# A change to a kernel

A Trainium2 kernel in raw Bass. Each change is traced through the code before it is run; then its result is given, and at the end why.

## The inputs

From the reference program:

~~~python
D_MODEL = 1024
BATCH = 1
SEQ = 256
DEPTH = 2
MEM_LEN = 256
N_EVEN = (DEPTH + 1) // 2
N_ODD = DEPTH // 2
D_FF = 2816
NORM_EPS = 1e-6
ATTN_BLOCK = 128
RET_HEADS = 4
RET_DK = 128
RET_DV = 128
RET_CHUNK = 128
RET_ROPE_BASE = 10000.0
SSM_HEADS = 8
SSM_HEAD_DIM = 64
SSM_D_INNER = SSM_HEADS * SSM_HEAD_DIM
SSM_D_STATE = 64
SSM_GROUPS = 2
SSM_CONV = 4
SSM_CHUNK = 128
SSM_CONV_DIM = SSM_D_INNER + 2 * SSM_GROUPS * SSM_D_STATE
EVEN_SPLITS = (RET_HEADS * RET_DK, RET_HEADS * RET_DK, RET_HEADS * RET_DV, RET_HEADS * RET_DV, SSM_D_INNER, SSM_CONV_DIM, SSM_HEADS)
EVEN_IN = sum(EVEN_SPLITS)
EVEN_MIX = RET_HEADS * RET_DV + SSM_D_INNER
NSA_HEADS = 8
NSA_KV_HEADS = 2
NSA_HEAD_DIM = 64
NSA_CMP_BLOCK = 32
NSA_CMP_STRIDE = 16
NSA_CMP_HIDDEN = 256
NSA_SEL_BLOCK = 64
NSA_TOPN = 16
NSA_WINDOW = 512
NSA_SEL_QBLOCK = 64
NSA_FORCE_SCORE = 1e6
SWA_HEADS = 8
SWA_KV_HEADS = 2
SWA_HEAD_DIM = 64
SWA_WINDOW = 128
ODD_IN = sum(ODD_SPLITS)
XATTN_HEADS = 4
~~~

The reference program's inputs, by name, type and shape:

~~~text
x: float32 [1, 256, 1024]
mem: float32 [1, 256, 1024]
norm_w: float32 [2, 4, 1024]
final_norm_w: float32 [1024]
mem_norm_w: float32 [1024]
ffn_w_gate: float32 [2, 2, 1024, 2816]
ffn_w_up: float32 [2, 2, 1024, 2816]
ffn_w_down: float32 [2, 2, 2816, 1024]
xattn_wq: float32 [2, 1024, 1024]
xattn_wkv: float32 [2, 1024, 2048]
xattn_wo: float32 [2, 1024, 1024]
even_w_in: float32 [1, 1024, 3336]
even_w_out: float32 [1, 1024, 1024]
ssm_conv_w: float32 [1, 4, 768]
ssm_conv_b: float32 [1, 768]
ssm_dt_bias: float32 [1, 8]
ssm_a_log: float32 [1, 8]
ssm_d: float32 [1, 8]
ssm_norm_w: float32 [1, 512]
odd_w_in: float32 [1, 1024, 2072]
odd_w_out: float32 [1, 1024, 1024]
nsa_cmp_pe: float32 [1, 2, 32, 64]
nsa_cmp_w1: float32 [1, 2, 2048, 256]
nsa_cmp_w2: float32 [1, 2, 256, 64]
swa_sinks: float32 [1, 8]
~~~

## The kernel

This version passes the check below. Parts that the changes do not touch are left out, as marked.

~~~python
from contextlib import ExitStack
import numpy as np
import concourse.bass as bass
from concourse import mybir
F32 = mybir.dt.float32
F32R = mybir.dt.float32r
BF16 = mybir.dt.bfloat16
ALU = mybir.AluOpType
ACT = mybir.ActivationFunctionType
AX = mybir.AxisListType
P = 128
SEQ, MEM, D = 256, 256, 1024
TT = SEQ // P
KT = D // P
DFF = 2816
CW = 256
FJ = DFF // CW
CHUNK = KT * CW
EPS = 1e-6
RING = 3
BIG = 1e30
RET_H, DK = 4, 128
# ... lines 23 to 26 left out
HD, NH = 64, 8
N_CMP, CMP_STRIDE, CMP_BLK = 15, 16, 32
# ... lines 29 to 57 left out
    scale = DK ** -0.5
# ... lines 59 to 78 left out
FFN_CHUNKS = 3 * FJ
# ... lines 80 to 88 left out
    for layer in range(2):
# ... lines 90 to 112 left out
def build(nc, d, out):
    at, n_chunks = chunk_plan()
    ctx = ExitStack()
    with ctx:
        def sb(name, shape, dt=F32):
            return ctx.enter_context(nc.sbuf_tensor(name, shape, dt))
        def sem(name):
            return ctx.enter_context(nc.semaphore(name))
        ps = ctx.enter_context(nc.psum_tensor("ps", [P, 8, 512], F32))
        x = sb("x", [P, TT, D])
        xn = sb("xn", [P, TT, D])
        hT = sb("hT", [P, KT, 2, SEQ], F32R)
        hT_hi, hT_lo = hT[:, :, 0, :], hT[:, :, 1, :]
        memT_hi = sb("memT_hi", [P, KT, MEM], F32R)
        memT_lo = sb("memT_lo", [P, KT, MEM], F32R)
        raw = sb("raw", [P, RING, CHUNK])
        w_hi = sb("w_hi", [P, RING, CHUNK], F32R)
        w_lo = sb("w_lo", [P, RING, CHUNK], F32R)
        xk = sb("xk", [P, KT, MEM])
        xv = sb("xv", [P, TT, D])
        norm_w = sb("norm_w_rows", [P, D])
        consts = sb("consts", [P, CONST_W])
        masks_f = xk[:, 0:3, :].rearrange("p a b -> p (a b)")
        masks = sb("masks", [P, MASK_W], BF16)
        msum = sb("msum", [P, 4])
# ... lines 138 to 143 stand in the diff
        small_w_lo = sb("small_w_lo", [P, SMALL_W], F32R)
        conv_w = sb("conv_w", [P, CONV_W, XT])
        conv_b = sb("conv_b", [P, XT])
        head_rows = sb("head_rows", [P, 4, SSM_H])
# ... lines 148 to 154 left out
        def part(at_, shape):
            size = int(np.prod(shape))
            assert at_ + size <= ARENA, (at_, shape)
            v = arena[:, at_:at_ + size]
            if len(shape) == 1:
                return v
            names = "abcde"[:len(shape)]
            sizes = {k: s for k, s in zip(names[1:], shape[1:])}
            return v.rearrange(f"p ({' '.join(names)}) -> p {' '.join(names)}", **sizes)
# ... lines 164 to 174 left out
        ident = const("ident")
        mem_rows = xv[:, :, :]
        raw_in = [sem(f"raw_in{i}") for i in range(RING)]
        hi_done = sem("hi_done")
        lo_done = sem("lo_done")
        chunks_used = sem("chunks_used")
        small_in = sem("small_in")
        x_in = [sem(f"x_in{t}") for t in range(TT)]
        ident_in = sem("ident_in")
        mem_in = sem("mem_in")
        norm_w_in = sem("norm_w_in")
        out_sent = sem("out_sent")
        consts_made = sem("consts_made")
        small_w_set = sem("small_w_set")
        row_done = sem("row_done")
        smalls_split = sem("smalls_split")
        neg_half_set = sem("neg_half_set")
        sq_done = sem("sq_done")
        rstd_done = sem("rstd_done")
        xn_done = sem("xn_done")
        transposed = sem("transposed")
# ... lines 196 to 202 stand in the diff
        gu_hi_done = sem("gu_hi_done")
        gu_done = sem("gu_done")
        oT_hi_done = sem("oT_hi_done")
        oT_done = sem("oT_done")
        kv_read = sem("kv_read")
        act_step, dve_step, pool_step = sem("act_step"), sem("dve_step"), sem("pool_step")
# ... lines 209 to 218 stand in the diff
            kind = name[0]
            if kind == "even":
# ... lines 221 to 238 left out
            if kind == "wq":
                return [(("k", CW), w_view(d["xattn_wq"][layer][:, i * CW:(i + 1) * CW]))]
            src = d["xattn_wo"][layer] if kind == "wo" else d["even_w_out" if layer == 0 else "odd_w_out"][0]
            return [(("k", D), src[2 * P * i:2 * P * (i + 1), :].rearrange("(k p) c -> p k c", p=P))]
# ... lines 243 to 248 stand in the diff
            slot = n % RING
            if n in named and named[n][0] == "odd" and named[n][1][0] == "q":
                src = raw[:, slot, :].rearrange("p (k g i c) -> p k g i c", g=2, i=2, c=HD)
                hi, lo = (w[:, slot, :].rearrange("p (k i g c) -> p k i g c", g=2, i=2, c=HD) for w in (w_hi, w_lo))
                return [(hi[:, :, i, :, :], lo[:, :, i, :, :], src[:, :, :, i, :]) for i in range(2)]
            return [(w_hi[:, slot, :], w_lo[:, slot, :], raw[:, slot, :])]
        def slot_k(n, width):
            return raw[:, n % RING, :].rearrange("p (k c) -> p k c", c=width)
        g_act = part(0, [512])
# ... lines 258 to 263 stand in the diff
            xpad = part(0, [XT, SEQ + 3])
            ld = xk[:, :, :].rearrange("p k c -> p (k c)").rearrange("p (t h s) -> p t h s", t=TT, h=SSM_H)
# ... lines 266 to 364 left out
        def small_loads():
            rows = [d["ssm_dt_bias"][0], d["ssm_a_log"][0], d["ssm_d"][0], d["swa_sinks"][0]]
            w_in = {"dt": d["even_w_in"][0][:, EVEN_IN - SSM_H:EVEN_IN], "gate": d["odd_w_in"][0][:, 1280:1304]}
            loads = [(consts[:, P:], d["consts"][:, P:]), (masks_f, d["masks"]),
                     (small_w[:, DT_AT:GATE_AT].rearrange("p (k c) -> p k c", k=KT), w_view(w_in["dt"])),
                     (small_w[:, GATE_AT:GATE_AT + KT * 3 * NH].rearrange("p (k c) -> p k c", k=KT),
                      w_view(w_in["gate"])),
                     (w2[:, 0, :, :], d["nsa_cmp_w2"][0, 0].rearrange("(t p) c -> p t c", p=P)),
                     (w2[:, 1, :, :], d["nsa_cmp_w2"][0, 1].rearrange("(t p) c -> p t c", p=P)),
                     (ssm_nw[:, :], d["ssm_norm_w"][0].partition_broadcast(P))]
            loads += [(head_rows[:, i, :], r.partition_broadcast(P)) for i, r in enumerate(rows)]
            return loads
        def strided_loads():
            loads = [(conv_b[:, :], d["ssm_conv_b"][0].rearrange("(t p) -> p t", p=P))]
            loads += [(conv_w[:, w, :], d["ssm_conv_w"][0, w].rearrange("(t p) -> p t", p=P))
                      for w in range(CONV_W)]
            loads += [(pe_pairs[:, kv, :], d["nsa_cmp_pe"][0, kv].rearrange("(i r) c -> (r c) i", r=2))
                      for kv in range(2)]
            return loads
        SMALL = 16 * (len(small_loads()) + len(strided_loads()))
        @block.sync
        def _(sp):
            def load(n, dst_view, src):
                if n >= RING:
                    sp.wait_ge(lo_done, n - RING + 1)
                sp.dma_start(dst_view, src).then_inc(raw_in[n % RING], 16)
            def named_chunks(first, last):
                for n in range(first, last):
                    if n >= RING:
                        sp.wait_ge(lo_done, n - RING + 1)
                    for (kind, arg), src in pieces_of(named[n]):
                        dst = slot_k(n, arg) if kind == "k" else slot_k(n, CW)[:, :, arg:arg + P]
                        sp.dma_start(dst, src).then_inc(raw_in[n % RING], 16)
            def ffn(layer, which, first=False):
                base = at["ffn", layer, which]
# ... lines 400 to 423 stand in the diff
            for t in range(TT):
                sp.dma_start(x[:, t, :], d["x"][0, t * P:(t + 1) * P, :]).then_inc(x_in[t], 16)
            ffn(0, 0, first=True)
            named_chunks(at["ffn", 0, 0] + FFN_CHUNKS, at["ffn", 0, 1])
            ffn(0, 1)
            named_chunks(at["ffn", 0, 1] + FFN_CHUNKS, at["ffn", 1, 0])
            ffn(1, 0)
            named_chunks(at["ffn", 1, 0] + FFN_CHUNKS, at["ffn", 1, 1])
# ... lines 432 to 438 stand in the diff
        @block.scalar
        def _(act):
            made, steps = [0], [0]
            def step(ins):
                steps[0] += 1
                ins.then_inc(act_step, 1)
                act.wait_ge(act_step, steps[0])
            def hi_upto(limit):
                for n in range(made[0], min(limit, n_chunks)):
                    act.wait_ge(raw_in[n % RING], landed(n))
                    if n >= RING:
                        act.wait_ge(chunks_used, n - RING + 1)
                    for hi, _, src in parts_of(n):
                        ins = nc.scalar.activation(hi, src, ACT.Copy)
                    ins.then_inc(hi_done, 1)
                    made[0] = n + 1
            def squares(v, src, ready, ahead=0, tiles=(0, 1)):
                for t in tiles:
                    if t:
                        hi_upto(ahead)
                    for h in range(2):
                        ready(t, h)
                        squared = ps[:, 2 * t + h, :] if v != 1 else mem_squares[:, t, h, :]
                        nc.scalar.activation(squared, src[:, t, h * 512:(h + 1) * 512], ACT.Square,
                                             scale=D ** -0.5, accum_out=msum[:, 2 * t + h:2 * t + h + 1])\
                          .then_inc(sq_done, 1)
            def evac_hi(w, dst, tiles=(0, 1)):
                for t in tiles:
# ... lines 467 to 474 stand in the diff
                    if v == 0:
# ... lines 476 to 487 stand in the diff
            def kv_chunk(layer, i):
                act.wait_ge(chunks_used, at["kv", layer, i] + 1)
                pv = ps[:, KV_BANK[layer][i], :].rearrange("p (a c) -> p a c", a=2)
                dst = xk[:, 2 * i:2 * i + 2, :] if i < 4 else xv[:, :, (i - 4) * CW:(i - 3) * CW]
                nc.scalar.activation(dst, pv, ACT.Copy).then_inc(kv_read, 1)
                hi_upto(at["kv", layer, i] + 4)
            def ffn(layer, which):
                f, base = 2 * layer + which, at["ffn", layer, which]
                def gate_out(j, used):
                    act.wait_ge(chunks_used, used)
                    if not isinstance(j, int) or j + f:
# ... lines 499 to 505 stand in the diff
                def up_out(j, used):
                    act.wait_ge(chunks_used, used)
                    if not isinstance(j, int) or j + f:
                        act.wait_ge(up_read, j + f * FJ)
                    nc.scalar.activation(up_lo, ps[:, 2:4, SEQ:], ACT.Copy).then_inc(up_copied, 1)
                def hidden(count, dst):
                    act.wait_ge(mult_done, count)
                    nc.scalar.activation(dst, gu.rearrange("p (k c) -> p k c", k=2),
                                         ACT.Copy).then_inc(gu_hi_done, 1)
                def turn(j, between=lambda c: None):
                    def split(m):
                        act.wait_ge(raw_in[m % RING], (j - 1) * 16 + landed(m))
                        act.wait_ge(chunks_used, (j - 1) * 3 + (m - RING + 1))
                        nc.scalar.activation(w_hi[:, m % RING, :], raw[:, m % RING, :], ACT.Copy).then_inc(hi_done, 1)
                    gate_out(j, j * 3 + base)
                    split(base + 2 + RING)
                    silu(j)
                    between(0)
                    up_out(j, j * 3 + (base + 1))
                    split(base + 3 + RING)
                    between(1)
                    act.wait_ge(chunks_used, j * 3 + (base + 2))
                    hidden(j + (f * FJ + 1), gu_hi)
                    split(base + 4 + RING)
# ... lines 530 to 545 stand in the diff
                silu(FJ - 1)
                up_out(FJ - 1, base + FFN_CHUNKS - 2)
                hidden((f + 1) * FJ, gu_hi_last)
# ... lines 549 to 551 left out
            def cross(layer):
                u = 4 * layer
                wq, wo = at["wq", layer, 0], at["wo", layer, 0]
# ... lines 555 to 805 left out
        def _(dve):
            made, steps, r = [0], [0], [0]
            V = nc.vector
            def step(ins):
                steps[0] += 1
                ins.then_inc(dve_step, 1)
                dve.wait_ge(dve_step, steps[0])
            def lo_upto(limit):
                for n in range(made[0], min(limit, n_chunks)):
                    dve.wait_ge(hi_done, n + 1)
                    for hi, lo, src in parts_of(n):
                        ins = V.tensor_tensor(lo, src, hi.bitcast(F32), ALU.subtract)
                    ins.then_inc(lo_done, 1)
# ... lines 819 to 855 stand in the diff
                    for h in range(2):
                        if t == 0 or h == 0:
                            dve.wait_ge(row_done, 3 * (r[0] - 1) + 2 * t + h + 1)
# ... lines 859 to 873 stand in the diff
                def product(j):
                    dve.wait_ge(silu_done, j + (f * FJ + 1))
                    dve.wait_ge(up_read, j + (f * FJ + 1))
                    if not isinstance(j, int) or j + f:
                        dve.wait_ge(gu_done, j + f * FJ)
                    V.tensor_tensor(gu, g_act, up.rearrange("p m c -> p (m c)"), ALU.mult).then_inc(mult_done, 1)
                def hidden_lo(j, hi, lo):
                    dve.wait_ge(gu_hi_done, j + (f * FJ + 1))
                    V.tensor_tensor(lo, gu.rearrange("p (k c) -> p k c", k=2), hi.bitcast(F32),
                                    ALU.subtract).then_inc(gu_done, 1)
                def turn(j, between=lambda c: None):
                    def split(m):
                        dve.wait_ge(hi_done, (j - 1) * 3 + (m + 1))
                        V.tensor_tensor(w_lo[:, m % RING, :], raw[:, m % RING, :],
                                        w_hi[:, m % RING, :].bitcast(F32), ALU.subtract).then_inc(lo_done, 1)
                    gate_sum(j)
                    split(base + 2 + RING)
                    between(0)
                    up_sum(j)
                    product(j)
                    split(base + 3 + RING)
                    between(1)
                    hidden_lo(j, gu_hi, gu_lo)
                    split(base + 4 + RING)
                    between(2)
                lo_upto(base + 3)
                gate_sum(0)
                lo_upto(base + 4)
                up_sum(0)
                product(0)
# ... lines 904 to 913 stand in the diff
                up_sum(FJ - 1)
                product(FJ - 1)
# ... lines 916 to 922 stand in the diff
                def maxima(h):
                    dve.wait_ge(xs_["s_mm"], u + h + 1)
                    V.tensor_reduce(cr.nmax[:, 2 * h:2 * h + 2], ps[:, 4 + h, :].rearrange("p (t c) -> p t c", t=2),
                                    axis=AX.X, op=ALU.max, negate=True).then_inc(xs_["nmax"], 1)
                def probabilities(h):
                    dve.wait_ge(xs_["p_exp"], 2 * (u + h + 1))
                    step(V.reciprocal(cr.fac[:, 2 * h:2 * h + 2], cr.rs[:, 2 * h:2 * h + 2]))
                    V.tensor_tensor(cr.p[:, h, :, :], cr.p[:, h, :, :],
                                    cr.fac[:, 2 * h:2 * h + 2].unsqueeze(2).to_broadcast([P, 2, MEM]),
                                    ALU.mult).then_inc(xs_["p_done"], 1)
# ... lines 933 to 936 left out
                    probabilities(h - 1)
                probabilities(XH - 1)
# ... lines 939 to 945 stand in the diff
                if i:
                    dve.wait_ge(es["rot_done"], i)
                pair = ps[:, e % 3, :].rearrange("p (t h i two) -> p t h i two", t=TT, h=2, two=2)
                cosr, sinr = const("cos", TT, 64), const("sin", TT, 64)
                for t in range(TT):
                    c, s = (v[:, t, :].unsqueeze(1).to_broadcast([P, 2, 64]) for v in (cosr, sinr))
                    for r, (which, table) in enumerate(((0, c), (1, s), (0, s), (1, c))):
                        ins = V.tensor_tensor(ev.rot[r][:, t, :, :],
                                              pair[:, t, :, :, which], table, ALU.mult)
                ins.then_inc(es["rot_read"], 1)
# ... lines 956 to 1155 left out
            def compress_in():
                dve.wait_ge(os_["pick_mm"], 1)
                for kv in range(2):
                    pairs = ps[:, 4, kv * 256:(kv + 1) * 256].rearrange("p (g n i) -> p g n i", g=2, i=8)
                    for half in range(2):
                        for g in range(2):
                            ins = V.tensor_tensor(
# ... lines 1163 to 1166 left out
                ins.then_inc(os_["xc_done"], 1)
                dve.wait_ge(os_["xc_hi_done"], 1)
                V.tensor_tensor(od.xc_lo, od.xc.rearrange("p k i g n -> p (k i g n)"), od.xc_hi.bitcast(F32),
                                ALU.subtract).then_inc(os_["xc_lo_done"], 1)
            def mem_rows_done(c):
                if c < 2:
                    norm_rows(1, tiles=(c,))
                else:
# ... lines 1175 to 1181 stand in the diff
            even()
# ... lines 1183 to 1191 stand in the diff
            odd()
# ... lines 1193 to 1199 stand in the diff
        def _(pool):
            G = nc.gpsimd
            steps = [0]
            def step(ins):
                steps[0] += 1
# ... lines 1205 to 1214 stand in the diff
                return G.tensor_tensor(dst, tmp, neg_half[:, 0:width], ALU.pow)
            def norm(v):
                for t in range(TT):
                    pool.wait_ge(sq_done, 4 * v + 2 * t + 2)
                    step(G.tensor_scalar(msq[:, t:t + 1], msum[:, 2 * t:2 * t + 1], msum[:, 2 * t + 1:2 * t + 2], EPS,
# ... lines 1220 to 1227 stand in the diff
                for i in range(4):
                    pool.wait_ge(es["rot_read"], i + 1)
                    a, b, c, e = ev.rot
                    dst = ev.q_rot if i < 2 else ev.k_rot
                    for t in range(TT):
# ... lines 1233 to 1235 left out
                        ins = G.tensor_tensor(dst[:, t, hs, 1, :], r[2], r[3], ALU.add)
                    ins.then_inc(es["rot_done"], 1)
# ... lines 1238 to 1246 left out
                G.tensor_tensor(ev.xh[:, 1], ev.xh[:, 1],
                                head_rows[:, 2, :].unsqueeze(2).to_broadcast([P, SSM_H, HP]),
                                ALU.mult).then_inc(es["dx_done"], 1)
# ... lines 1250 to 1253 left out
            def seg_weights(t):
                pool.wait_ge(es["conv_done"], 3)
                pool.wait_ge(es["dta_done"], 1)
# ... lines 1257 to 1263 stand in the diff
            norm(0)
            norm(1)
            pool.wait_ge(small_in, SMALL)
            norm(2)
            even()
            for v in range(3, 10):
                norm(v)
                if v == norm_no(1, 1):
                    pool.wait_ge(hT_done, 4 * SETS["norm", 1, 1] + 4)
                    G.memset(od.kcT, 0.0)
                    G.memset(od.xc_hi_wide[:, 960:].bitcast(F32), 0.0)
                    G.memset(od.xc_lo_wide[:, 960:].bitcast(F32), 0.0).then_inc(os_["zeros_set"], 1)
        @block.tensor
        def _(pe):
            mm = nc.tensor.matmul
# ... lines 1279 to 1282 left out
            def cols(w, n, k, width, lo, hi):
                return w[:, n % RING, k * width + lo:k * width + hi]
            def to_features(n, dst, a_hi, a_lo, tiles=(0, 1), col0=0):
                for m in tiles:
                    lo, hi = col0 + m * P, col0 + (m + 1) * P
                    for k in range(KT):
                        last = product3(dst[:, m * SEQ:(m + 1) * SEQ],
# ... lines 1290 to 1302 stand in the diff
                for t in tiles:
                    ts = slice(t * P, (t + 1) * P)
                    for k in range(KT):
# ... lines 1306 to 1309 left out
            def down(n, a_hi, a_lo, first, final, last_bank=None):
                for t in range(TT):
                    ts = slice(t * P, (t + 1) * P)
                    for h in range(2):
                        if last_bank and t and h:
                            last_bank()
                        for k in range(2):
                            last = product3(ps[:, 4 + 2 * t + h, :], a_hi[:, k, ts], a_lo[:, k, ts],
                                            cols(w_hi, n, k, D, h * 512, (h + 1) * 512),
                                            cols(w_lo, n, k, D, h * 512, (h + 1) * 512),
                                            first and k == 0, final and k == 1)
                        if final and 2 * t + h < 3:
                            last.then_inc(row_done, 1)
# ... lines 1323 to 1355 stand in the diff
                    last = product3(ps[:, 3, 0:SEQ], small_w_hi[:, c0:c0 + P], small_w_lo[:, c0:c0 + P],
                                    hT_hi[:, k, :], hT_lo[:, k, :], k == 0, k == KT - 1)
# ... lines 1358 to 1364 left out
            def ffn(layer, which):
                f, base = 2 * layer + which, at["ffn", layer, which]
# ... lines 1367 to 1384 stand in the diff
                    hidden_down(j + f * FJ, n + 2, first, False)
                turn(1, True)
                with pe.Fori(2, FJ) as j:
# ... lines 1388 to 1727 left out
            def values(r):
# ... lines 1729 to 1737 left out
                for h in range(4):
                    out_ps = ps[64 * (h % 2):64 * (h % 2) + 64, bank, (h // 2) * SEQ:(h // 2 + 1) * SEQ]
                    first = True
                    for w in units:
# ... lines 1742 to 1747 left out
                        first = False
                    if a == 1:
# ... lines 1750 to 1755 stand in the diff
            pe.wait_ge(smalls_split, 1)
            even()
# ... lines 1758 to 1787 left out
~~~

## The check

Each version is built for the chip and then run in the instruction-level simulator with its race detector on. The run must end, and the outputs must be finite and agree with the reference within bounds. A version can fail by a data race, a semaphore race, a deadlock, NaN or inf, wrong values, a read of memory that it has not written, or a refusal by the build. The simulator fills memory that was never written with NaN and refuses most reads of bytes that still belong to an earlier tile.

## Change 1, to the kernel above

~~~diff
--- before.py
+++ after.py
@@ -138,6 +138,8 @@
         msq = sb("msq", [P, 16])
         rstd = sb("rstd", [P, 2])
         neg_half = sb("neg_half", [P, 8])
+        half_rstd = sb("half_rstd", [P, 2])
+        norm_cols = sb("norm_cols", [P, 2 * 4 * KT])
         DT_AT, GATE_AT, SMALL_W = 0, KT * SSM_H, KT * SSM_H + KT * 3 * NH + 120
         small_w = xk[:, :, :].rearrange("p k c -> p (k c)")[:, 1024:1024 + SMALL_W]
         small_w_hi = sb("small_w_hi", [P, SMALL_W], F32R)
@@ -196,7 +198,10 @@
         hT_hi_done = sem("hT_hi_done")
         hT_done = sem("hT_done")
         x_added = sem("x_added")
-        gate_copied, gate_read = sem("gate_copied"), sem("gate_read")
+        gate_copied, gate_read, gate_scaled = sem("gate_copied"), sem("gate_read"), sem("gate_scaled")
+        norm_flat_in, norm_cols_mm, norm_cols_done = sem("norm_flat_in"), sem("norm_cols_mm"), sem("norm_cols_done")
+        first_half_done, cols_hi_done, half_done = sem("first_half_done"), sem("cols_hi_done"), sem("half_done")
+        row_mm, row_read = sem("row_mm"), sem("row_read")
         up_copied, up_read = sem("up_copied"), sem("up_read")
         silu_done = sem("silu_done")
         mult_done = sem("mult_done")
@@ -209,10 +214,16 @@
         SETS = {("norm", 0, 0): 0, "mem": 1, ("norm", 0, 1): 2, "mix0": 3, ("norm", 0, 2): 4,
                 ("norm", 0, 3): 5, ("norm", 1, 0): 6, ("norm", 1, 1): 7, ("norm", 1, 2): 8,
                 ("norm", 1, 3): 9}
-        def row_bank(w, t, kh):
-            return 2 * t + kh
         def norm_no(layer, i):
             return 1 + 4 * layer + i if layer or i else 0
+        ROWS = {v: i for i, v in enumerate((1, 2, 3, 6, 7, 9))}
+        HI_SETS = {w: i for i, w in enumerate((SETS["mem"], SETS["norm", 0, 1], SETS["mix0"], SETS["norm", 0, 2],
+                                               SETS["norm", 1, 1], SETS["norm", 1, 2]))}
+        def block_order(w):
+            return [(0, 0), (1, 0), (0, 1), (1, 1)] if w == 0 else [(0, 0), (0, 1), (1, 0), (1, 1)]
+        def norm_col(v, k):
+            c = (v - 1 if v else 0) * KT + k
+            return norm_cols[:, c:c + 1]
         def w_view(ap):
             return ap.rearrange("(k p) c -> p k c", p=P)
         def pieces_of(name):
@@ -243,6 +254,7 @@
         order = sorted((v, k) for k, v in at.items() if k[0] != "ffn")
         named = {v: k for v, k in order}
         pieces = [len(pieces_of(named[n])) if n in named else 1 for n in range(n_chunks)]
+        pieces[0] = 2
         def landed(n):
             return 16 * sum(pieces[m] for m in range(n % RING, n + 1, RING))
         def parts_of(n):
@@ -258,6 +270,8 @@
         gu = part(512, [512])
         gate_lo, gate, up_lo, up = (part(1024 + 512 * i, [2, SEQ]) for i in range(4))
         mem_squares = part(3072, [TT, 2, 512])
+        rstd_row = part(6144, [SEQ])
+        norm_flat = part(6400, [P])[0:2 * 4 * KT, :]
         gu_hi, gu_lo, gu_hi_last, gu_lo_last = (
             arena_r[:, i * 512:(i + 1) * 512].rearrange("p (k c) -> p k c", k=2) for i in range(4))
         class Even:
@@ -400,24 +414,36 @@
                 gate, up = (d[w][layer, which].rearrange("(k p) (j c) -> j p k c", p=P, c=CW)
                             for w in ("ffn_w_gate", "ffn_w_up"))
                 down = d["ffn_w_down"][layer, which].rearrange("(j k p) c -> j p k c", k=2, p=P)
-                load(base, slot_k(base, CW), gate[0])
+                if first:
+                    for kh in range(2):
+                        ks = slice(4 * kh, 4 * kh + 4)
+                        sp.dma_start(slot_k(base, CW)[:, ks, :], gate[0][:, ks, :]).then_inc(raw_in[0], 16)
+                else:
+                    load(base, slot_k(base, CW), gate[0])
                 load(base + 1, slot_k(base + 1, CW), up[0])
                 def turn(j):
                     for c, (w, width, row) in enumerate(((gate, CW, j + 1), (up, CW, j + 1), (down, D, j))):
                         n = base + 2 + c
-                        if not (first and isinstance(j, int) and c == 0):
+                        if not (first and isinstance(j, int) and j == 0 and c == 0):
                             sp.wait_ge(lo_done, j * 3 + (n - RING + 1))
-                        sp.dma_start(slot_k(n, width), w[bass.ds(row, 1)].rearrange("a p k c -> (a p) k c"))\
+                        sp.dma_start(slot_k(n, width),
+                                     w[bass.ds(row, 1)].rearrange("a p k c -> (a p) k c"))\
                           .then_inc(raw_in[n % RING], 16)
                 if first:
                     turn(0)
+                    turn(1)
                     sp.dma_start(mem_rows, d["mem"][0].rearrange("(t p) c -> p t c", p=P)).then_inc(mem_in, 16)
-                    for dst, src in small_loads():
-                        sp.dma_start(dst, src).then_inc(small_in, 16)
-                    with nc.allow_non_contiguous_dma(reason="a few KB of per-channel columns"):
-                        for dst, src in strided_loads():
+                    tables = small_loads()
+                    for j in range(2, 6):
+                        turn(j)
+                        for dst, src in tables[3 * (j - 2):3 * (j - 1)]:
                             sp.dma_start(dst, src).then_inc(small_in, 16)
-                with sp.Fori(1 if first else 0, FJ - 1) as j:
+                    for j, (a, b) in ((6, (0, 4)), (7, (4, 7))):
+                        turn(j)
+                        with nc.allow_non_contiguous_dma(reason="a few KB of per-channel columns"):
+                            for dst, src in strided_loads()[a:b]:
+                                sp.dma_start(dst, src).then_inc(small_in, 16)
+                with sp.Fori(8 if first else 0, FJ - 1) as j:
                     turn(j)
                 n = base + FFN_CHUNKS - 1
                 load(n, slot_k(n, D), down[FJ - 1])
@@ -432,7 +458,7 @@
             ffn(1, 1)
             for t in range(TT):
                 for h in range(2):
-                    sp.wait_ge(xn_done, 4 * 9 + 2 * t + h + 1)
+                    sp.wait_ge(xn_done, 4 * ROWS[9] + 2 * t + h + 1)
                     hs = slice(h * 512, (h + 1) * 512)
                     sp.dma_start(out[0, t * P:(t + 1) * P, hs], xn[:, t, hs]).then_inc(out_sent, 16)
             sp.wait_ge(out_sent, 2 * 16 * TT)
@@ -467,8 +493,15 @@
                     for kh in range(2):
                         act.wait_ge(transposed, 4 * w + 2 * t + kh + 1)
                         nc.scalar.activation(dst[:, 4 * kh:4 * kh + 4, t * P:(t + 1) * P],
-                                             ps[:, row_bank(w, t, kh), :].rearrange("p (k c) -> p k c", c=P),
+                                             ps[:, 2 * t + kh, :].rearrange("p (k c) -> p k c", c=P),
                                              ACT.Copy).then_inc(hT_hi_done, 1)
+            def weighted_hi(v, w, blocks):
+                for t, kh in blocks:
+                    act.wait_ge(transposed, 4 * w + block_order(w).index((t, kh)) + 1)
+                    for k in range(4):
+                        nc.scalar.activation(hT_hi[:, 4 * kh + k, t * P:(t + 1) * P],
+                                             ps[:, 2 * t + kh, k * P:(k + 1) * P], ACT.Copy,
+                                             scale=norm_col(v, 4 * kh + k)).then_inc(cols_hi_done, 1)
             def norm(layer, i, ahead=0):
                 v = norm_no(layer, i)
                 def ready(t, h):
@@ -476,12 +509,25 @@
                         act.wait_ge(x_in[t], 16)
                     else:
                         act.wait_ge(x_added, 4 * (v - 2) + 2 * t + h + 1)
-                squares(v, x, ready, ahead)
                 if v == 0:
-                    evac_hi(0, hT_hi, tiles=(0,))
-                    hi_upto(1)
-                    evac_hi(0, hT_hi, tiles=(1,))
+                    act.wait_ge(norm_cols_mm, 1)
+                    nc.scalar.activation(norm_cols[:, :], ps[:, 4, 0:2 * 4 * KT], ACT.Copy).then_inc(norm_cols_done, 1)
+                    act.wait_ge(norm_cols_done, 1)
+                    weighted_hi(0, 0, block_order(0)[:2])
+                    act.wait_ge(raw_in[0], 16)
+                    nc.scalar.activation(w_hi[:, 0, 0:CHUNK // 2], raw[:, 0, 0:CHUNK // 2],
+                                         ACT.Copy).then_inc(first_half_done, 1)
+                    weighted_hi(0, 0, block_order(0)[2:])
+                    act.wait_ge(raw_in[0], landed(0))
+                    nc.scalar.activation(w_hi[:, 0, CHUNK // 2:], raw[:, 0, CHUNK // 2:], ACT.Copy).then_inc(hi_done, 1)
+                    made[0] = 1
+                    squares(0, x, ready)
+                elif i in (0, 3):
+                    w = SETS["norm", layer, i]
+                    weighted_hi(v, w, block_order(w))
+                    squares(v, x, ready)
                 else:
+                    squares(v, x, ready, ahead)
                     evac_hi(SETS["norm", layer, i], hT_hi)
                 if ("norm", layer, i) in FILL:
                     kv_chunk(*FILL["norm", layer, i])
@@ -499,7 +545,7 @@
                         act.wait_ge(gate_read, j + f * FJ)
                     nc.scalar.activation(gate_lo, ps[:, 0:2, SEQ:], ACT.Copy).then_inc(gate_copied, 1)
                 def silu(j):
-                    act.wait_ge(gate_read, j + (f * FJ + 1))
+                    act.wait_ge(gate_scaled, j + (f * FJ + 1))
                     if not isinstance(j, int) or j + f:
                         act.wait_ge(mult_done, j + f * FJ)
                     nc.scalar.activation(g_act, gate.rearrange("p m c -> p (m c)"), ACT.Silu).then_inc(silu_done, 1)
@@ -530,16 +576,23 @@
                     between(2)
                 hi_upto(base + 3)
                 gate_out(0, base + 1)
+                act.wait_ge(row_mm, f + 1)
+                nc.scalar.activation(rstd_row[:, :], ps[:, 3, 0:SEQ], ACT.Copy).then_inc(row_read, 1)
                 hi_upto(base + 4)
                 silu(0)
                 up_out(0, base + 2)
                 hi_upto(base + 5)
                 hidden(f * FJ + 1, gu_hi)
                 if f == 0:
-                    turn(1, lambda c: c and squares(1, mem_rows, lambda t, h: act.wait_ge(mem_in, 16), tiles=(c - 1,)))
-                    turn(2, small_tables)
-                with act.Fori(1 if f else 3, FJ - 1) as j:
-                    turn(j)
+                    for j in range(1, 4):
+                        turn(j)
+                    turn(4, lambda c: c and squares(1, mem_rows, lambda t, h: act.wait_ge(mem_in, 16), tiles=(c - 1,)))
+                    for j in range(5, 9):
+                        turn(j)
+                    turn(9, small_tables)
+                else:
+                    with act.Fori(1, FJ - 1) as j:
+                        turn(j)
                 made[0] = base + FFN_CHUNKS - 1
                 gate_out(FJ - 1, base + FFN_CHUNKS - 3)
                 hi_upto(base + FFN_CHUNKS)
@@ -819,37 +872,42 @@
                     made[0] = n + 1
             def norm_rows(v, ahead=0, tiles=(0, 1)):
                 src = mem_rows if v == 1 else x
-                dve.wait_ge(norm_w_in, 16 * (v + 1))
+                dve.wait_ge(norm_w_in, 16 * (ROWS[v] + 1))
                 for t in tiles:
                     if t:
                         lo_upto(ahead)
                     dve.wait_ge(rstd_done, 2 * v + t + 1)
-                    if v == 1 or v == 2:
-                        dve.wait_ge(transposed, 4 * (v - 1) + 2 * t + 2)
+                    if v == 2:
+                        dve.wait_ge(transposed, 4 * SETS["mem"] + 2 * t + 2)
                     for h in range(2):
                         hs = slice(h * 512, (h + 1) * 512)
                         V.scalar_tensor_tensor(xn[:, t, hs], src[:, t, hs], rstd[:, t:t + 1], norm_w[:, hs],
                                                ALU.mult, ALU.mult).then_inc(xn_done, 1)
+            def weighted_lo(v, w, f, blocks):
+                for t, kh in blocks:
+                    b = block_order(w).index((t, kh))
+                    dve.wait_ge(cols_hi_done, 16 * f + 4 * b + 4)
+                    for k in range(4):
+                        ks, ts = 4 * kh + k, slice(t * P, (t + 1) * P)
+                        ins = V.scalar_tensor_tensor(hT_lo[:, ks, ts], ps[:, 2 * t + kh, k * P:(k + 1) * P],
+                                                     norm_col(v, ks), hT_hi[:, ks, ts].bitcast(F32),
+                                                     ALU.mult, ALU.subtract)
+                    ins.then_inc(hT_done, 1)
             def evac_lo(w, hi, lo, tiles=(0, 1)):
                 for t in tiles:
                     for kh in range(2):
-                        dve.wait_ge(hT_hi_done, 4 * w + 2 * t + kh + 1)
+                        dve.wait_ge(hT_hi_done, 4 * HI_SETS[w] + 2 * t + kh + 1)
                         ks, ts = slice(4 * kh, 4 * kh + 4), slice(t * P, (t + 1) * P)
-                        V.tensor_tensor(lo[:, ks, ts], ps[:, row_bank(w, t, kh), :].rearrange("p (k c) -> p k c", c=P),
+                        V.tensor_tensor(lo[:, ks, ts], ps[:, 2 * t + kh, :].rearrange("p (k c) -> p k c", c=P),
                                         hi[:, ks, ts].bitcast(F32), ALU.subtract).then_inc(hT_done, 1)
             def norm(layer, i, ahead=0):
                 norm_rows(norm_no(layer, i), ahead)
-                if layer == 0 and i == 0:
-                    evac_lo(0, hT_hi, hT_lo, tiles=(0,))
-                    lo_upto(1)
-                    evac_lo(0, hT_hi, hT_lo, tiles=(1,))
-                else:
-                    evac_lo(SETS["norm", layer, i], hT_hi, hT_lo)
+                evac_lo(SETS["norm", layer, i], hT_hi, hT_lo)
             def oT_lo(count, k0, bank):
                 dve.wait_ge(oT_hi_done, count)
                 V.tensor_tensor(hT_lo[:, k0:k0 + 2, :], ps[:, bank, :].rearrange("p (a c) -> p a c", a=2),
                                 hT_hi[:, k0:k0 + 2, :].bitcast(F32), ALU.subtract).then_inc(oT_done, 1)
-            def add_residual(last_chunk, coef, norm=None):
+            def add_residual(last_chunk, coef, norm=None, next_ffn=None):
                 r[0] += 1
                 lo_upto(last_chunk + 2)
                 for t in range(TT):
@@ -859,15 +917,25 @@
                         else:
                             dve.wait_ge(chunks_used, last_chunk + 1)
                         xs = x[:, t, h * 512:(h + 1) * 512]
-                        V.scalar_tensor_tensor(xs, ps[:, 4 + 2 * t + h, :], coef, xs,
+                        by = coef if isinstance(coef, float) else coef[:, t:t + 1]
+                        V.scalar_tensor_tensor(xs, ps[:, 4 + 2 * t + h, :], by, xs,
                                                ALU.mult, ALU.add).then_inc(x_added, 1)
                         if t == 0 and h == 0 and norm in FILL:
                             lo_upto(last_chunk + 3)
+                        if next_ffn is not None and t + h:
+                            layer, i = norm[1], norm[2]
+                            blocks = {(0, 1): [(0, 0)], (1, 0): [(0, 1)], (1, 1): [(1, 0), (1, 1)]}[t, h]
+                            weighted_lo(norm_no(layer, i), SETS[norm], next_ffn, blocks)
             def ffn(layer, which):
                 f, base = 2 * layer + which, at["ffn", layer, which]
                 def gate_sum(j):
                     dve.wait_ge(gate_copied, j + (f * FJ + 1))
                     V.tensor_tensor(gate, gate_lo, ps[:, 0:2, 0:SEQ], ALU.add).then_inc(gate_read, 1)
+                    if isinstance(j, int) and j == 0:
+                        dve.wait_ge(row_read, f + 1)
+                    dve.wait_ge(gate_read, j + (f * FJ + 1))
+                    V.tensor_tensor(gate, gate, rstd_row[:, :].unsqueeze(1).to_broadcast([P, 2, SEQ]),
+                                    ALU.mult).then_inc(gate_scaled, 1)
                 def up_sum(j):
                     dve.wait_ge(up_copied, j + (f * FJ + 1))
                     V.tensor_tensor(up, up_lo, ps[:, 2:4, 0:SEQ], ALU.add).then_inc(up_read, 1)
@@ -904,10 +972,15 @@
                 lo_upto(base + 5)
                 hidden_lo(0, gu_hi, gu_lo)
                 if f == 0:
-                    turn(1)
-                    turn(2, mem_rows_done)
-                with dve.Fori(1 if f else 3, FJ - 1) as j:
-                    turn(j)
+                    for j in range(1, 5):
+                        turn(j)
+                    turn(5, lambda c: c < 2 and mem_rows_done(c))
+                    for j in range(6, 9):
+                        turn(j)
+                    turn(9, lambda c: c == 2 and mem_rows_done(c))
+                else:
+                    with dve.Fori(1, FJ - 1) as j:
+                        turn(j)
                 made[0] = base + FFN_CHUNKS - 1
                 gate_sum(FJ - 1)
                 lo_upto(base + FFN_CHUNKS)
@@ -916,7 +989,9 @@
                 hidden_lo(FJ - 1, gu_hi_last, gu_lo_last)
                 if f == 0:
                     evac_lo(SETS["mem"], memT_hi, memT_lo)
-                add_residual(base + FFN_CHUNKS - 1, 0.5, ("norm", layer + which, 1 - which))
+                dve.wait_ge(half_done, 2 * f + 2)
+                add_residual(base + FFN_CHUNKS - 1, half_rstd, ("norm", layer + which, 1 - which),
+                             f + 1 if f == 1 else None)
             def cross(layer):
                 u = 4 * layer
                 wq, wo = at["wq", layer, 0], at["wo", layer, 0]
@@ -939,7 +1014,7 @@
                 lo_upto(wq + 6)
                 for h in range(XH):
                     oT_lo(OT_BASE[f"cross{layer}"] + h + 1, 2 * h, h)
-                add_residual(wo + 3, 1.0, ("norm", layer, 3))
+                add_residual(wo + 3, 1.0, ("norm", layer, 3), 2 * layer + 1)
             def rotate(e, i):
                 E = at["even", "x0"]
                 dve.wait_ge(chunks_used, E + e + 1)
@@ -1175,7 +1250,7 @@
                     dve.wait_ge(consts_made, 1)
                     V.tensor_tensor(small_w_lo[:, :], small_w, small_w_hi[:, :].bitcast(F32),
                                     ALU.subtract).then_inc(smalls_split, 1)
-            norm(0, 0)
+            weighted_lo(0, 0, 0, block_order(0))
             ffn(0, 0)
             norm(0, 1)
             lo_upto(at["even", "x0"] + 3)
@@ -1183,9 +1258,7 @@
             norm(0, 2, ahead=at["wq", 0, 0] + 1)
             lo_upto(at["wq", 0, 0] + 3)
             cross(0)
-            norm(0, 3)
             ffn(0, 1)
-            norm(1, 0)
             ffn(1, 0)
             norm(1, 1)
             lo_upto(at["odd", ODD_ORDER[0]] + 3)
@@ -1193,7 +1266,6 @@
             norm(1, 2, ahead=at["wq", 1, 0] + 1)
             lo_upto(at["wq", 1, 0] + 3)
             cross(1)
-            norm(1, 3)
             ffn(1, 1)
             norm_rows(9)
         @block.gpsimd
@@ -1205,10 +1277,10 @@
                 ins.then_inc(pool_step, 1)
                 pool.wait_ge(pool_step, steps[0])
             def load_norm_w(v):
-                if v:
-                    pool.wait_ge(xn_done, 4 * v)
+                if ROWS[v]:
+                    pool.wait_ge(xn_done, 4 * ROWS[v])
                 src = d["mem_norm_w"] if v == 1 else d["final_norm_w"] if v == 9 else \
-                    d["norm_w"][(v - 1) // 4, (v - 1) % 4] if v else d["norm_w"][0, 0]
+                    d["norm_w"][(v - 1) // 4, (v - 1) % 4]
                 pool.dma_start(norm_w[:, :], src.partition_broadcast(P)).then_inc(norm_w_in, 16)
             def inv_rms(dst, tmp, src, width, count):
                 step(G.tensor_scalar(tmp, src, 1.0 / count, EPS, ALU.mult, ALU.add))
@@ -1220,8 +1292,12 @@
                                          ALU.add, ALU.add))
                     G.tensor_tensor(rstd[:, t:t + 1], msq[:, t:t + 1], neg_half[:, 0:1],
                                     ALU.pow).then_inc(rstd_done, 1)
-                if v < 9:
-                    load_norm_w(v + 1)
+                if v in (0, 4, 5, 8):
+                    pool.wait_ge(rstd_done, 2 * v + 2)
+                    G.tensor_scalar(half_rstd[:, :], rstd[:, :], 0.5, None, ALU.mult).then_inc(half_done, 2)
+                later = [u for u in ROWS if ROWS[u] == sum(r <= v for r in ROWS)]
+                if later and (v == 0 or v in ROWS):
+                    load_norm_w(later[0])
             def even():
                 pool.wait_ge(x_added, 4)
                 G.memset(ev.xpad[:, :, 0:CONV_W - 1], 0.0).then_inc(es["xpad_zero"], 1)
@@ -1257,7 +1333,7 @@
                 for h in range(SSM_H):
                     G.tensor_scalar(ev.ld[:, t, h, :], const("after"),
                                     ev.dta[:, 8 * t + h:8 * t + h + 1], None, ALU.mult).then_inc(es["ld_done"], 1)
-            load_norm_w(0)
+            pool.dma_start(norm_flat[:, :], d["norm_w"].rearrange("l i (k p) -> (l i k) p", p=P)).then_inc(norm_flat_in, 16)
             G.memset(neg_half[:, :], -0.5).then_inc(neg_half_set, 1)
             pool.wait_ge(neg_half_set, 1)
             G.memset(small_w[:, SMALL_W - 120:], 0.0).then_inc(small_w_set, 1)
@@ -1290,13 +1366,15 @@
                                         cols(w_hi, n, k, CW, lo, hi), cols(w_lo, n, k, CW, lo, hi),
                                         a_hi[:, k, :], a_lo[:, k, :], k == 0, k == KT - 1)
                 return last
-            def to_features_wide(n, bank0):
+            def wide_hi(n, bank0, tiles=(0, 1), ks=range(KT)):
+                for m in tiles:
+                    for k in ks:
+                        mm(ps[:, bank0 + m, :], cols(w_hi, n, k, CW, m * P, (m + 1) * P),
+                           hT[:, k, :, :].rearrange("p a c -> p (a c)"), start=k == 0, stop=False)
+            def wide_lo(n, bank0):
                 for m in range(2):
-                    lo, hi = m * P, (m + 1) * P
                     for k in range(KT):
-                        mm(ps[:, bank0 + m, :], cols(w_hi, n, k, CW, lo, hi),
-                           hT[:, k, :, :].rearrange("p a c -> p (a c)"), start=k == 0, stop=False)
-                        last = mm(ps[:, bank0 + m, SEQ:], cols(w_lo, n, k, CW, lo, hi), hT[:, k, 0, :],
+                        last = mm(ps[:, bank0 + m, SEQ:], cols(w_lo, n, k, CW, m * P, (m + 1) * P), hT[:, k, 0, :],
                                   start=False, stop=k == KT - 1)
                 return last
             def to_tokens(n, dst, width, a_hi, a_lo, col0=0, tiles=(0, 1)):
@@ -1323,33 +1401,39 @@
                 return last
             def used(ins):
                 return ins.then_inc(chunks_used, 1)
-            def transposes(w, ready, tiles=(0, 1)):
-                for t in tiles:
-                    for kh in range(2):
-                        ready(t, kh)
-                        for k in range(4):
-                            c = (4 * kh + k) * P
-                            last = nc.tensor.transpose(ps[:, row_bank(w, t, kh), k * P:(k + 1) * P],
-                                                       xn[:, t, c:c + P], ident)
-                        last.then_inc(transposed, 1)
+            def transposes(w, ready, src=xn):
+                for t, kh in block_order(w):
+                    ready(t, kh)
+                    for k in range(4):
+                        c = (4 * kh + k) * P
+                        last = nc.tensor.transpose(ps[:, 2 * t + kh, k * P:(k + 1) * P],
+                                                   src[:, t, c:c + P], ident)
+                    last.then_inc(transposed, 1)
             def mem_turned():
                 pe.wait_ge(gate_read, FJ)
                 pe.wait_ge(up_read, FJ)
-                transposes(SETS["mem"], lambda t, kh: pe.wait_ge(xn_done, 8))
+                transposes(SETS["mem"], lambda t, kh: pe.wait_ge(xn_done, 4 * ROWS[1] + 2 * t + kh + 1))
             def norm(v, key):
                 def ready(t, kh):
-                    pe.wait_ge(xn_done, 4 * v + 2 * t + kh + 1)
+                    if v in ROWS:
+                        pe.wait_ge(xn_done, 4 * ROWS[v] + 2 * t + kh + 1)
+                    elif v:
+                        pe.wait_ge(x_added, 4 * (v - 2) + 2 * t + kh + 1)
+                    else:
+                        pe.wait_ge(x_in[t], 16)
                     if v == 2:
                         pe.wait_ge(hT_done, 4 * SETS["mem"] + 2 * t + kh + 1)
+                src = xn if v in ROWS else x
                 if key in FILL:
                     layer, i = FILL[key]
                     pe.wait_ge(x_added, 4 * (v - 2) + 1)
                     kv_half(layer, i, 0)
-                    transposes(SETS[key], ready)
+                    transposes(SETS[key], ready, src)
                     used(kv_half(layer, i, 1))
                 else:
-                    transposes(SETS[key], ready)
-                pe.wait_ge(hT_done, 4 * SETS[key] + 4)
+                    transposes(SETS[key], ready, src)
+                if v in ROWS:
+                    pe.wait_ge(hT_done, 4 * SETS[key] + 4)
             def small_features(w0, width):
                 for k in range(KT):
                     c0 = w0 + k * width
@@ -1367,18 +1451,41 @@
                 def hidden_down(j, n, first, final):
                     pe.wait_ge(gu_done, j)
                     used(down(n, gu_hi_last if final else gu_hi, gu_lo_last if final else gu_lo, first, final))
+                w, v = SETS["norm", layer, 3 * which], norm_no(layer, 3 * which)
+                pe.wait_ge(hT_done, 4 * w + (3 if f else 2))
+                if f:
+                    pe.wait_ge(hi_done, base + 1)
+                else:
+                    pe.wait_ge(first_half_done, 1)
+                wide_hi(base, 0, ks=range(4))
+                pe.wait_ge(hT_done, 4 * w + 4)
+                pe.wait_ge(hi_done, base + 1)
+                wide_hi(base, 0, ks=range(4, KT))
                 pe.wait_ge(lo_done, base + 1)
-                used(to_features_wide(base, 0))
+                used(wide_lo(base, 0))
+                pe.wait_ge(rstd_done, 2 * v + 2)
+                for t in range(TT):
+                    last = mm(ps[:, 3, t * P:(t + 1) * P], rstd[:, t:t + 1].to_broadcast([P, P]), ident,
+                              start=True, stop=True)
+                last.then_inc(row_mm, 1)
+                pe.wait_ge(hi_done, base + 2)
+                wide_hi(base + 1, 2, tiles=(0,))
+                pe.wait_ge(row_read, f + 1)
+                wide_hi(base + 1, 2, tiles=(1,))
                 pe.wait_ge(lo_done, base + 2)
-                used(to_features_wide(base + 1, 2))
+                used(wide_lo(base + 1, 2))
                 def turn(j, first):
                     n = base + 2
                     pe.wait_ge(gate_read, j + f * FJ)
+                    pe.wait_ge(hi_done, j * 3 + (n + 1 - 3))
+                    wide_hi(n, 0)
                     pe.wait_ge(lo_done, j * 3 + (n + 1 - 3))
-                    used(to_features_wide(n, 0))
+                    used(wide_lo(n, 0))
                     pe.wait_ge(up_read, j + f * FJ)
+                    pe.wait_ge(hi_done, j * 3 + (n + 2 - 3))
+                    wide_hi(n + 1, 2)
                     pe.wait_ge(lo_done, j * 3 + (n + 2 - 3))
-                    used(to_features_wide(n + 1, 2))
+                    used(wide_lo(n + 1, 2))
                     pe.wait_ge(lo_done, j * 3 + (n + 3 - 3))
                     if first and 0 < f < 3:
                         pe.wait_ge(kv_read, 8 + f)
@@ -1750,6 +1857,9 @@
                         last = mm(out_ps, od.vc[0:N_CMP, g, :], od.pcT[0:N_CMP, 4 * g + h, :], start=False, stop=True)
                 last.then_inc(os_["pv_mm"], 1)
             pe.wait_ge(ident_in, 16)
+            pe.wait_ge(norm_flat_in, 16)
+            nc.tensor.transpose(ps[:, 4, 0:2 * 4 * KT], norm_flat[:, :], ident[0:2 * 4 * KT, 0:2 * 4 * KT])\
+              .then_inc(norm_cols_mm, 1)
             norm(0, ("norm", 0, 0))
             ffn(0, 0)
             norm(2, ("norm", 0, 1))
~~~

### Trace

**1. The diff, hunk by hunk.**
- SBUF: adds `half_rstd` [P,2] and `norm_cols` [P,64].
- Semaphores: adds `gate_scaled`, `norm_flat_in`, `norm_cols_mm`, `norm_cols_done`, `first_half_done`, `cols_hi_done`, `half_done`, `row_mm`, `row_read`.
- Tables: `row_bank` is replaced by a literal `2 * t + kh`. `ROWS`, `HI_SETS`, `block_order` and `norm_col` are new.
- `pieces[0] = 2`; arena parts `rstd_row` (6144 to 6400) and `norm_flat` (6400 to 6528).
- SP: chunk 0 comes as two DMAs on `raw_in[0]`; table loads are spread over turns 2 to 7; `out` waits use `ROWS`.
- ACT: `weighted_hi`, a split first chunk, the row copy, turns unrolled for f=0.
- DVE: `weighted_lo`, `gate_scaled`, residual by `half_rstd`.
- Pool: `load_norm_w` by `ROWS`, `half_rstd`, the `norm_flat` load.
- PE: `wide_hi`/`wide_lo`, transposes of raw `x`, the row matmul in bank 3, the `norm_flat` transpose in bank 4.

**2. Is the algebra kept?** The gate is multiplied by the rstd row before Silu. Up stays unscaled, and the residual uses 0.5·rstd per token through `coef[:, t:t + 1]`. Down is linear, so the missing factor returns there. `norm_col(v, k)` gives column 0 for v=0, 24 for v=4, 32 for v=5 and 56 for v=8. These match the rows of `"l i (k p) -> (l i k) p"`. The values agree.

**3. Norm-weight loads.** `ROWS` is {1:0, 2:1, 3:2, 6:3, 7:4, 9:5}. After `norm(0)` the count is 0, so v=1 loads with no wait. After v=1, v=2 loads on `xn_done` 4; after v=3, v=6 on 12; after v=7, v=9 on 20. `norm_rows` adds 4 for each of those v in that order. `norm_w_in` at `16 * (ROWS[v] + 1)` matches.

**4. Who writes `norm_cols` and `rstd_row` before they are read?** PE waits `norm_flat_in`, transposes [64,128] into bank 4, and ACT copies under `norm_cols_mm` and waits `norm_cols_done`. DVE reads the columns behind `cols_hi_done`, which ACT posts afterwards. The row is built by a matmul after `rstd_done` 2v+2 and copied under `row_mm` f+1. DVE waits `row_read` f+1 at j=0. Bank 3 is then reused by `wide_hi(base + 1, 2, tiles=(1,))` only after `row_read`. These reads are covered.

**5. `half_rstd` reuse.** For v=5 Pool waits `sq_done` 22, which follows `x_added` 16, so the f=1 residual has read the old value. `half_done` rises by 2 on v=0, 4, 5, 8, and DVE waits 2f+2: 2, 4, 6, 8. The counts agree. The Trainium skill gives compute semaphores an increment of 1, and `.then_inc(half_done, 2)` departs from that; whether the builder objects is not shown.

**6. Later sets: can DVE and PE block each other?** Cross 0, v=4. Transposes wait `x_added` 8+2t+kh+1. After residual (0,1), count 10, DVE waits for block (0,0), whose transpose needs only 9. After (1,0) it waits for (0,1), needing 10. After (1,1) it takes the last two, needing 11 and 12. Each wait rests on additions already made. `cols_hi_done` reaches 16f+4b+4, four per block. Where a FILL is present, the chunk split at residual (0,0) must already have its hi part from ACT lines that are left out. In the old code, too, that wait came before the second tile's `hi_upto`, so the moved squares do not change it.

**7. PE start of ffn for f>0.** The wait is `hT_done` 4w+3. The order is (0,0), (0,1), (1,0), so banks 0, 1, 2 have been read. `wide_hi(base, 0, ks=range(4))` needs k 0 to 3 of both token tiles, blocks (0,0) and (1,0), and writes banks 0 and 1. Both conditions hold.

**8. The same for f=0.** `block_order(0)` is (0,0), (1,0), (0,1), (1,1). Banks at `2 * t + kh` are 0, 2, 1, 3. PE waits `hT_done` 2, so blocks (0,0) and (1,0) are out: the operands k 0 to 3 are complete, but only banks 0 and 2 are free. PE also waits `first_half_done` 1.

`wide_hi` then runs `for m in tiles` over 0 and 1, writing `ps[:, bank0 + m, :]`, so m=1 writes bank 1 with `start=k == 0`. Bank 1 holds block (0,1). Does anything hold PE until that block is read? ACT posts `first_half_done` before `weighted_hi(0, 0, block_order(0)[2:])`, and that call is what reads bank 1. DVE reads bank 1 in `weighted_lo` at b=2, posting `hT_done` 3. PE's next wait, `pe.wait_ge(hT_done, 4 * w + 4)`, stands after the write.

So PE's write to bank 1 is unordered with the ACT read and with the DVE read. The skill's PSUM page says that two engines on one bank and quadrant at once collide and that nothing arbitrates. If the write lands first, block (0,1) of `hT` is lost as well.

**9. Chunk 0 in halves.** Two DMAs each add 16 to `raw_in[0]`, with no wait between them. ACT does `act.wait_ge(raw_in[0], 16)` and reads `raw[:, 0, 0:CHUNK // 2]`. The skill's DMA page says that with two DMAs in flight on one semaphore, the later one's engine completions can fill the count before the first has landed. The second wait uses `landed(0)` = 32, which is sound. The partial wait at 16 is a second fault. It is a semaphore race if the detector counts DMAs of one queue as unordered, and it stands before step 8 in the chain.

**10. Remaining places.** SP: turn 0 skips the wait only at c=0, n=2; turn 1 now waits `lo_done` 3. The table slices 0 to 12 cover the 11 small loads, and 0 to 7 cover the 7 strided loads, so `SMALL` is met. In `gate_sum`, DVE's second write of `gate` waits `gate_read`; ACT's Silu waits `gate_scaled`. The next `gate_sum` comes after `product`, which waited `silu_done`.

**11. Weighing.** Two unordered places were found, both in the first FFN's start. The bank 1 write against ACT's and DVE's reads has no ordering chain at all, on any schedule. The shared `raw_in[0]` count depends on how the detector treats two DMAs of one queue, so it ranks second although it comes slightly earlier. The forecast is a data race on PSUM bank 1 between PE's first wide matmul and the evacuation of block (0,1), with a semaphore race on `raw_in[0]` as the alternative.

Verdict before the run: it fails with a data race (chance of passing: 4 in 100).

### Result

The version failed with a semaphore race.

~~~text
SemaphoreRace: Activation (I-437) waits for semaphore $100 raw_in0 >= 16, which can be met by SP (I-54) (incremented it to 16) and also by SP (I-55) (incremented it to 32): on hardware the wait may pass after either.
~~~

## Trying a fix

Step 9 found this: `raw_in0 >= 16` at I-437 can be met by either half's DMA, I-54 or I-55. The first half needs its own semaphore. Also mended: step 8's bank 1 write, and `squares`, whose PSUM scratch now overlaps raw-`x` transposes and wide matmuls.

~~~diff
--- before.py
+++ after.py
@@ -202,5 +202,5 @@
         norm_flat_in, norm_cols_mm, norm_cols_done = sem("norm_flat_in"), sem("norm_cols_mm"), sem("norm_cols_done")
         first_half_done, cols_hi_done, half_done = sem("first_half_done"), sem("cols_hi_done"), sem("half_done")
-        row_mm, row_read = sem("row_mm"), sem("row_read")
+        row_mm, row_read, first_half_in = sem("row_mm"), sem("row_read"), sem("first_half_in")
         up_copied, up_read = sem("up_copied"), sem("up_read")
         silu_done = sem("silu_done")
@@ -255,5 +255,4 @@
         named = {v: k for v, k in order}
         pieces = [len(pieces_of(named[n])) if n in named else 1 for n in range(n_chunks)]
-        pieces[0] = 2
         def landed(n):
             return 16 * sum(pieces[m] for m in range(n % RING, n + 1, RING))
@@ -418,5 +417,6 @@
                     for kh in range(2):
                         ks = slice(4 * kh, 4 * kh + 4)
-                        sp.dma_start(slot_k(base, CW)[:, ks, :], gate[0][:, ks, :]).then_inc(raw_in[0], 16)
+                        sp.dma_start(slot_k(base, CW)[:, ks, :], gate[0][:, ks, :])\
+                          .then_inc(raw_in[0] if kh else first_half_in, 16)
                 else:
                     load(base, slot_k(base, CW), gate[0])
@@ -485,5 +485,5 @@
                     for h in range(2):
                         ready(t, h)
-                        squared = ps[:, 2 * t + h, :] if v != 1 else mem_squares[:, t, h, :]
+                        squared = ps[:, 2 * t + h, :] if v != 1 and v in ROWS else mem_squares[:, t, h, :]
                         nc.scalar.activation(squared, src[:, t, h * 512:(h + 1) * 512], ACT.Square,
                                              scale=D ** -0.5, accum_out=msum[:, 2 * t + h:2 * t + h + 1])\
@@ -515,5 +515,5 @@
                     act.wait_ge(norm_cols_done, 1)
                     weighted_hi(0, 0, block_order(0)[:2])
-                    act.wait_ge(raw_in[0], 16)
+                    act.wait_ge(first_half_in, 16)
                     nc.scalar.activation(w_hi[:, 0, 0:CHUNK // 2], raw[:, 0, 0:CHUNK // 2],
                                          ACT.Copy).then_inc(first_half_done, 1)
@@ -1458,6 +1458,8 @@
                 else:
                     pe.wait_ge(first_half_done, 1)
-                wide_hi(base, 0, ks=range(4))
+                wide_hi(base, 0, tiles=(0, 1) if f else (0,), ks=range(4))
                 pe.wait_ge(hT_done, 4 * w + 4)
+                if not f:
+                    wide_hi(base, 0, tiles=(1,), ks=range(4))
                 pe.wait_ge(hi_done, base + 1)
                 wide_hi(base, 0, ks=range(4, KT))
~~~

Each half now has one possible poster, and without `pieces[0] = 2` every `landed` count matches 16 per chunk. Bank 1 is written only after `hT_done` 4. For v = 0, 4, 5 and 8 the squares go to `mem_squares`, whose earlier contents are likely dead by the awaited `x_added`. The risks are the left-out arena layouts, one more semaphore, and faults hidden so far in left-out lines; a pass is more likely than not. Chance of passing: 77 in 100.

The patched version passed the check.

The pass confirms the separate count, the bank 1 order and the moved squares together; none was tested alone, and no chip ran it. The patch cures the fault, giving up tile 1's early start on `ks=range(4)` at f = 0. "overlaps raw-`x` transposes" holds for the banks, not for the time at which PE writes them: ACT awaits all four blocks' `transposed` before `squares`, and among what may still be pending are DVE's reads of those blocks. "16 per chunk" should be per piece. For v = 0 the squares await `x_in`, not `x_added`. That `mem_squares` is free was a guess at left-out lines.

## Why change 1 failed

Among DMA increments on one semaphore, as here, one that a wait does not count is harmless only if ordered after the wait or after the counted increments, as settled from the tools' source; the second half's was neither. Before the change one `load` filled chunk 0, and the slot's next load waited for `lo_done`. A chip could be harmed too: the DMA page reports stale reads observed on trn2 from this pattern (this kernel not run there).

The trace in hindsight. Step 9 found the right pair and noted that it stands earlier in the chain, but step 11 ranked it second, "depends on how the detector treats two DMAs of one queue". The page that step 9 cites settles the chip's side: completion is not FIFO per issuing engine, so the order of the two DMAs on SP could not protect the wait. The report shows that the detector counts either DMA as able to meet it.

Step 8's bank 1 race follows from the printed code, but the run reported only the semaphore race. The patched version removes it by holding tile 1's first matmuls, at f = 0, until all four blocks have been read.

Step 6 weighed the moved squares only for blocking, and no step asked which banks they write; step 7's two conditions hold, but it did not ask whether these squares still write banks 0 and 1. In the failing version `squared = ps[:, 2 * t + h, :] if v != 1` makes ACT write banks 0 to 3 for v = 0, 4, 5, 8 while DVE's `weighted_lo` may still read some of them and PE's gate matmuls fill banks 0 and 1; ACT's printed waits cover neither (no run showed it). The patched version sends those squares to `mem_squares`.

To carry over. When a consumer waits for part of the count on a semaphore that several DMAs increment, as when one load is split in two, check that every increment the wait does not count is ordered after the wait or after the increments it counts; without that order a partial count does not identify which DMA landed.
